# A change to a kernel

A Trainium2 kernel in Tile for eight cores. Each change is traced through the code before it is run; then its result is given, and at the end why.

## The inputs

From the reference program:

~~~python
D_MODEL = 1024
BATCH = 1
SEQ = 1024
DEPTH = 2
GRID_W = 64
CTX_LEN = 256
N_MIXERS = 2
EPS = 1e-6
D_RNN = 1024
RG_BLOCKS = 8
RG_BLOCK = D_RNN // RG_BLOCKS
CONV_W = 4
CONV_LEFT = 2
RG_C = 8.0
DA_HEADS = 8
DA_HEAD_DIM = D_MODEL // DA_HEADS // 2
ROPE_THETA = 10000.0
Q_BLOCK = 128
N_EXPERTS = 32
N_GROUPS = 4
EXPERTS_PER_GROUP = N_EXPERTS // N_GROUPS
TOP_K = 2
D_EXPERT = 512
MOE_BLOCK = 128
kernel_name = 'hybrid_rglru_diffattn_groupmoe_block'
_drawn_inputs = setup_float32
def setup_float32(seed: int = 0) -> dict:
    key = jax.random.key(0)
    ks = iter(jax.random.split(key, 40))
    f32 = jnp.float32
    nrm = lambda shape, sc: jax.random.normal(next(ks), shape, f32) * sc
    n_rg = (DEPTH + N_MIXERS - 1) // N_MIXERS
    n_da = DEPTH // N_MIXERS
    D = D_MODEL
    a8 = jax.random.uniform(next(ks), (n_rg, 2, D_RNN), f32, 0.9, 0.999)
    p = a8 ** (1.0 / RG_C)
    rg_lambda = jnp.log(p) - jnp.log1p(-p)
    return {
        'x': nrm((BATCH, SEQ, D), 1.0),
        'c': nrm((BATCH, D), 1.0),
        'ctx': nrm((BATCH, CTX_LEN, D), 1.0),
        'c_ctx': nrm((D,), 1.0),
        'w_mod': nrm((DEPTH, D, 6 * D), 0.5 * D ** -0.5),
        'b_mod': nrm((DEPTH, 6 * D), 0.02),
        'norm1_g': 1.0 + nrm((DEPTH, D), 0.05),
        'norm2_g': 1.0 + nrm((DEPTH, D), 0.05),
        'rg_w_in': nrm((n_rg, D, 2 * D_RNN), D ** -0.5),
        'rg_conv_w': nrm((n_rg, CONV_W, D_RNN), CONV_W ** -0.5),
        'rg_conv_b': nrm((n_rg, D_RNN), 0.02),
        'rg_gate_a_w': nrm((n_rg, 2, RG_BLOCKS, RG_BLOCK, RG_BLOCK), RG_BLOCK ** -0.5),
        'rg_gate_a_b': nrm((n_rg, 2, D_RNN), 0.02),
        'rg_gate_x_w': nrm((n_rg, 2, RG_BLOCKS, RG_BLOCK, RG_BLOCK), RG_BLOCK ** -0.5),
        'rg_gate_x_b': nrm((n_rg, 2, D_RNN), 0.02),
        'rg_lambda': rg_lambda,
        'rg_w_out': nrm((n_rg, D_RNN, D), D_RNN ** -0.5),
        'da_w_qkv': nrm((n_da, D, 3 * D), D ** -0.5),
        'da_lambda': nrm((n_da, 4, DA_HEAD_DIM), 0.1),
        'da_subln_g': 1.0 + nrm((n_da, 2 * DA_HEAD_DIM), 0.05),
        'da_w_o': nrm((n_da, D, D), D ** -0.5),
        'router_w': nrm((D, N_EXPERTS), D ** -0.5),
        'router_bias': nrm((N_EXPERTS,), 0.01),
        'moe_w_gate': nrm((DEPTH, N_EXPERTS, D, D_EXPERT), D ** -0.5),
        'moe_w_up': nrm((DEPTH, N_EXPERTS, D, D_EXPERT), D ** -0.5),
        'moe_w_down': nrm((DEPTH, N_EXPERTS, D_EXPERT, D), D_EXPERT ** -0.5),
        'final_g': 1.0 + nrm((D,), 0.05),
    }
def setup_float32(seed=0):
    import zlib
    import numpy as np
    out = dict(_drawn_inputs(seed))
    spreads = {}
    factors = {'rg_gate_a_b': 6.961, 'rg_gate_x_b': 4.724, 'da_subln_g': 4.146}
    for name, (base, spread) in spreads.items():
        noise = np.random.default_rng([zlib.crc32(name.encode()), seed]).standard_normal(out[name].shape)
        drawn = base * np.exp(spread * noise) if base else spread * noise
        out[name] = __import__('jax').numpy.asarray(drawn.astype(out[name].dtype))
    for name, factor in factors.items():
        out[name] = (out[name] * factor).astype(out[name].dtype)
    return out
def setup_inputs():
    return {k: jnp.asarray(v).astype(jnp.bfloat16) for k, v in setup_float32(0).items()}
~~~

## The kernel

This version passes the check below. Parts that the changes do not touch are left out, as marked.

~~~python
import math
import numpy as np
import ml_dtypes
import concourse.bass as bass
from concourse import mybir
BF = mybir.dt.bfloat16
F = mybir.dt.float32
HF = mybir.dt.float16
U32 = mybir.dt.uint32
I32 = mybir.dt.int32
A = mybir.ActivationFunctionType
O = mybir.AluOpType
X = mybir.AxisListType.X
# ... lines 14 to 21 stand in the diff
        "b_mod": (None, R8),
        "rg_conv_w": (None, None, R8),
        "rg_conv_b": (None, R8),
# ... lines 25 to 30 left out
def rope_np():
    t = np.arange(1024)
    inv = 1.0 / (10000.0 ** (np.arange(16, dtype=np.float32) / 16))
    ang = np.stack([t // 64, t % 64], -1).astype(np.float32)[:, :, None] * inv
    ang = np.broadcast_to(ang[:, :, None, :], (1024, 2, 2, 16)).reshape(1024, 64)
    c, s = np.cos(ang).T, np.sin(ang).T
    cs = np.concatenate([np.concatenate([c, c], 0), np.concatenate([s, s], 0)], 1)
    rot = np.zeros((128, 128), np.float32)
# ... lines 39 to 45 left out
def kernel(tc, ins, outs):
# ... lines 47 to 49 left out
    V, S, G, T = nc.vector, nc.scalar, nc.gpsimd, nc.tensor
    ident_np = np.eye(128, dtype=np.float32)
    tri_np = np.triu(np.ones((128, 128), np.float32))
    cs_np, rot_np = rope_np()
    cb = nc.inline_tensor(np.concatenate([ident_np, tri_np, np.ones((128, 128), np.float32), rot_np], 1).astype(bf), name="cbf")
    cf = nc.inline_tensor(ident_np, name="cidf")
    ccs = nc.inline_tensor(cs_np.astype(bf), name="crope")
    p_i = np.arange(128, dtype=np.float32)
    cols = [np.stack([r * 160 + p_i, np.ones(128)], 1) for r in range(8)]
    cols += [np.stack([(g * 4 + p_i // 32) * 160 + 128 + p_i % 32, np.ones(128)], 1) for g in range(2)]
# ... lines 60 to 78 stand in the diff
    ozc = nc.inline_tensor(oz_np.astype(bf), name="ozc")
    htab = [nc.dram_tensor("htab0", [1280, 1024], BF), nc.dram_tensor("htab1", [1024, 1024], BF)]
    yt_ = [nc.dram_tensor("ytab%d" % h, [1280, 512], BF) for h in range(2)]
    ytab = [[t_[:] for t_ in yt_], [t_[0:1024, :] for t_ in yt_]]
    def exch(outap, inap, kind, pat):
        with tc.collective(replica_groups=RG, shared_outs=[outap], sems=1) as cc:
            inc = cc.remote_dma_broadcast_einops(outap, inap, remote_sem=cc.sems[0], **{kind: pat})
            cc.wait_inc(cc.sems[0], inc, acquire=[outap])
    def pools(stack, **kw):
        g = tc.tile_pool(**kw)
        p = g.__enter__()
        stack.append(g)
# ... lines 91 to 95 left out
    identb, trib, onesb, rotb = (cbt[:, i * 128:(i + 1) * 128] for i in range(4))
    identf = P.tile([128, 128], F, name="identf")
    ch = P.tile([128, 772], HF, name="ch")
    dmy = P.tile([128, 2], F, name="dmy")
# ... lines 100 to 106 stand in the diff
    xo = P.tile([128, 8, 160], F, name="xo")
    rw = P.tile([128, 8, 32], BF, name="rw")
    rbias = P.tile([128, 32], BF, name="rbias")
# ... lines 110 to 114 left out
    PS = pools(EPs, name="PSE", bufs=2, space=bass.MemoryType.PSUM)
    EN = mybir.EngineType
    rows = Ep.tile([28, 128], BF, name="rows")
# ... lines 118 to 131 left out
    G.memset(zr[:], 0.0)
    xt_ = {}
    def load_mod(l):
        nc.sync.dma_start(out=wmod[l][:], in_=ins["w_mod"][l].rearrange("(k p) f -> p k f", p=128))
    def load_win(h):
        nc.sync.dma_start(out=win[:, :, h * 128:h * 128 + 128], in_=ins["rg_w_in"][0].rearrange("(k p) f -> p k f", p=128)[:, :, bass.ds(pid * 128 + 1024 * h, 128)])
# ... lines 138 to 140 left out
    def proc_x(t, act):
        tp = PS.tile([128, 8, 128], BF, name="tpx", tag="tp")
# ... lines 143 to 166 left out
        S.dma_start(out=rows[a:a + n, :], in_=src)
    for a, n, src in rl2[:2]:
        S.dma_start(out=rows2[a:a + n, :], in_=src)
    for a, n, src in rl2[2:]:
        G.dma_start(out=rows2[a:a + n, :], in_=src)
    S.dma_start(out=lv[:], in_=ins["da_lambda"][:].broadcast_to([128, 4, 64]))
    S.dma_start(out=cm[:], in_=cmf[:])
    S.dma_start(out=identf[:], in_=cf[:])
# ... lines 175 to 290 left out
    def row_rstd(ci):
        o, n = CH[ci]
        t0, tn = o // 128, n // 128
        rp = PS.tile([128, 512], F, name="rps", tag="tp")
# ... lines 295 to 314 left out
        mp = PS.tile([128, 512], F, name="cps", tag="mm", bufs=4)
# ... lines 316 to 319 left out
    for ci in (2, 0, 1):
# ... lines 321 to 323 left out
    for ci in (2, 0, 1):
# ... lines 325 to 348 left out
    def chain(i):
        if len(wl) >= 2:
            tc.add_manual_dep(i.ins, wl[-2].ins.name, mybir.DependencyInfo(mybir.DependencyClass.Sync, mybir.DependencyReason.DATA), reason="at most two large loads in flight")
# ... lines 352 to 354 left out
    for t_ in yt_:
# ... lines 356 to 363 left out
        for ci in ((2, 0, 1), (2, 1, 0))[d]:
            o, n = CH[ci]
            mp = PS.tile([128, 512], F, name="gps", tag="mm", bufs=4)
# ... lines 367 to 377 left out
    big = Ep.tile([128, 4, 1280], F, name="hbig", tag="xT")
# ... lines 379 to 398 left out
    at, b = ats[0], tis[0]
    for o, n in parts:
        G.tensor_tensor(b[:, o:o + n], b[:, o:o + n], trs[0][:, o:o + n], op=O.mult)
    at, b = ats[1], tis[1]
# ... lines 403 to 407 left out
    at, b = ats[0], tis[0]
# ... lines 409 to 418 left out
    def warm(psp, tag, bufs, w, r, cnt, wp=None):
        if wp is None:
            wp = psp.tile([128, 512], F, name="warm", tag=tag, bufs=bufs)
        n_ = int(np.prod(r.shape[1:]))
        o_ = wp[:, 0:n_] if len(r.shape) == 2 else wp[:, 0:n_].rearrange("p (a b) -> p a b", b=r.shape[-1])
        for _ in range(cnt):
            T.matmul(o_, w, r, start=True, stop=True)
# ... lines 426 to 428 left out
    SEG = [(0, 128, 0), (128, 32, 1)]
# ... lines 430 to 437 left out
    def residual(op_fn, l, m, segs, pool, psp, tag, bufs, pre, nxt=None):
        n = segs[-1][0] + segs[-1][1]
        rp = psp.tile([128, 160], F, name="rp", tag=tag, bufs=bufs)
        S.activation(dmy[:, 0:1], pre, A.Sqrt, bias=epst, scale=0.0)
        for kk in range(8):
            op = op_fn(kk)
            for (o, nn, c) in segs:
                V.scalar_tensor_tensor(xo[:, kk, o:o + nn], op[:, o:o + nn], mv(l, m, c)[:, kk:kk + 1], xo[:, kk, o:o + nn], op0=O.mult, op1=O.add)
            sq = pool.tile([128, 160], BF, name="rsq", bufs=3)
            S.activation(sq[:, 0:n], xo[:, kk, 0:n], A.Square)
            T.matmul(rp[:, 0:n], onesb, sq[:, 0:n], start=(kk == 0), stop=(kk == 7))
        rs = P.tile([128, 160], F, name="rs", bufs=1)
        S.activation(rs[:, 0:n], rp[:, 0:n], A.Sqrt, bias=epst, scale=1.0 / 1024)
        ri = P.tile([128, 160], F, name="ri", bufs=1)
        V.reciprocal(ri[:, 0:n], rs[:, 0:n])
        if nxt is not None:
            S.activation(dmy[:, 1:2], rs[:, 0:1], nxt, scale=0.0)
        return ri
    def mm_out(w, z, n, psp, tag, bufs):
        def fn(kk):
            op = psp.tile([128, 160], F, name="ops", tag=tag, bufs=bufs)
            for k in range(8):
                T.matmul(op[:, 0:n], w[:, k, kk * 128:(kk + 1) * 128], z[:, k, 0:n], start=(k == 0), stop=(k == 7))
            return op
        return fn
    def normmod(pool, rs, l, mshift, gv, segs, h):
        n = segs[-1][0] + segs[-1][1]
        t1 = pool.tile([128, 8, 160], F, name="nm_t1", tag="nm_t1")
        gsh = [(gsc(pool, l, mshift + 1, gv, c, "nm_g%d" % c), mv(l, mshift, c)) for (_, _, c) in segs]
        for hf in range(2):
            ks = slice(hf * 4, hf * 4 + 4)
            V.tensor_tensor(t1[:, ks, 0:n], xo[:, ks, 0:n], rs[:, 0:n].unsqueeze(1).broadcast_to([128, 4, n]), op=O.mult)
            for (o, nn, c) in segs:
                gs, sh = gsh[c]
                for k in range(hf * 4, hf * 4 + 4):
                    if c == 0 and k % 4:
                        V.tensor_scalar(h[:, k, o:o + nn], t1[:, k, o:o + nn], gs[:, k:k + 1], sh[:, k:k + 1], op0=O.mult, op1=O.add)
                    elif c == 0:
                        S.activation(h[:, k, o:o + nn], t1[:, k, o:o + nn], A.Identity, bias=sh[:, k:k + 1], scale=gs[:, k:k + 1])
                    elif k % 2 == 0:
                        S.activation(h[:, k, o:o + nn], t1[:, k, o:o + nn], A.Identity, bias=sh[:, k:k + 1], scale=gs[:, k:k + 1])
# ... lines 479 to 486 stand in the diff
        falls = pool.tile([128, 8, 2], BF, name="falls")
# ... lines 488 to 494 stand in the diff
                op = comb(kk)
                V.scalar_tensor_tensor(xo[:, kk, 0:128], op[:, 0:128], mv(1, 5, 0)[:, kk:kk + 1], xo[:, kk, 0:128], op0=O.mult, op1=O.add)
                V.tensor_scalar(ft[:, kk, :], xo[:, kk, 0:128], fing[:, kk:kk + 1], None, op0=O.mult)
                sq = pool.tile([128, 128], BF, name="fsq", bufs=2)
# ... lines 499 to 505 stand in the diff
                    V.reciprocal(fst[:, 1:2], fst[:, 0:1])
                    V.tensor_copy(frs[:, 0:1], fst[:, 1:2])
                    V.tensor_tensor(frs[:, 1:2], fst[:, 1:2], frs[:, 0:1], op=O.subtract)
                    incs[2] = cc.remote_dma_broadcast_einops(falls[:], frs[:], remote_sem=cc.sems[2], repeat="R p f -> S p R f")
                if kk % 4 == 3:
                    S.copy(fr[:, h, :], tp[:])
                    incs[h] = cc.remote_dma_broadcast_einops(fall[:, h], fr[:, h], remote_sem=cc.sems[h], repeat="R p f -> S p R f")
            cc.wait_inc(cc.sems[0], incs[0], acquire=[fall[:, 0]])
            cc.wait_inc(cc.sems[2], incs[2], acquire=[falls[:]])
            cc.wait_inc(cc.sems[1], incs[1], acquire=[fall[:, 1]])
        V.tensor_tensor(rst[:], falls[:, :, 0], falls[:, :, 1], op=O.add)
        dst = outs[0][0].rearrange("(r p) (h f) -> p h r f", p=128, h=2)
        for h in range(2):
            for r in range(8):
                if r % 3 == 1:
                    S.activation(fall[:, h, r], fall[:, h, r], A.Copy, scale=rst[:, r:r + 1])
                else:
                    V.tensor_scalar(fall[:, h, r], fall[:, h, r], rst[:, r:r + 1], None, op0=O.mult)
                if r % 4 == 3:
                    nc.sync.dma_start(out=dst[:, h, r - 3:r + 1], in_=fall[:, h, r - 3:r + 1])
    def moe(l, rs, wg, wu, wd, side, mid=None):
        ctx = l == 0
        ns = 2 if ctx else 1
        n = 160 if ctx else 128
        segs = SEG[:ns]
        nt = 8 * ns
        w_ = slice(0, ns)
        ms, m2s, m3s = [], [], []
        M = pools(ms, name="M%d" % l, bufs=1, side=side)
# ... lines 535 to 540 stand in the diff
        h2l = M2.tile([128, 8, 128 * ns], BF, name="h2l")
        if ctx:
            G.memset(h2b[:, :, 160:256], 0.0)
            G.memset(h2l[:, :, 160:256], 0.0)
        normmod(M2, rs, l, 3, n2g, segs, h2)
        for hf in range(2):
            ks = slice(hf * 4, hf * 4 + 4)
            S.copy(h2b[:, ks, 0:n], h2[:, ks, 0:n])
# ... lines 549 to 562 stand in the diff
        gs4 = M.tile([128, 2, 4], F, name="gs4")
        gm = M.tile([128, 2], F, name="gm")
        m8 = M.tile([128, 2, 8], F, name="m8")
# ... lines 566 to 570 left out
        with tc.collective(replica_groups=RG, shared_outs=[htab[l][:], infa[:]], sems=ns + 2) as cc:
            incs = [None, None]
            def send(si, f0, f1, sem):
                o, nn, c = segs[si]
                return cc.remote_dma_broadcast_einops(tab[:, o:o + nn, f0:f1], rowsb[0:nn, si, f0:f1], remote_sem=sem, repeat="R p f -> S R p f")
            if ctx:
                incs[1] = send(1, 0, 1024, cc.sems[1])
            incx = send(0, 0, 512, cc.sems[ns + 1])
            for si in range(ns):
                for hi_, hx_ in enumerate((h2b, h2l)):
                    for k in range(8):
                        T.matmul(lg[:, si, :], hx_[:, k, si * 128:(si + 1) * 128], rw[:, k, :], start=(hi_ == 0 and k == 0), stop=(hi_ == 1 and k == 7))
            S.activation(sg[:, w_], lg[:, w_], A.Sigmoid)
            V.tensor_tensor(ss[:, w_], sg[:, w_], rbias[:].unsqueeze(1).broadcast_to([128, ns, 32]), op=O.add)
            for si in range(ns):
# ... lines 586 to 588 left out
            V.tensor_reduce(gm[:, w_], gs4[:, w_], axis=X, op=O.max)
            V.tensor_tensor(gs4[:, w_], gs4[:, w_], gm[:, w_].unsqueeze(2).broadcast_to([128, ns, 4]), op=O.is_lt)
            V.scalar_tensor_tensor(ss[:, w_].rearrange("p s (g e) -> p (s g) e", g=4), gs4[:, w_].rearrange("p s g -> p (s g)").unsqueeze(2).broadcast_to([128, 4 * ns, 8]),
                                   -1e30, ss[:, w_].rearrange("p s (g e) -> p (s g) e", g=4), op0=O.mult, op1=O.add)
            for si in range(ns):
                V.max(m8[:, si], ss[:, si])
            for si in range(ns):
                V.max_index(e8[:, si], m8[:, si], ss[:, si])
            V.tensor_copy(e8f[:, w_], e8[:, w_, 0:2])
            V.tensor_tensor(oh[:, w_].rearrange("p s k e -> p (s k) e"), iota32.unsqueeze(1).broadcast_to([128, 2 * ns, 32]),
                            e8f[:, w_].rearrange("p s k -> p (s k)").unsqueeze(2).broadcast_to([128, 2 * ns, 32]), op=O.is_equal)
            V.tensor_tensor(msk[:, 0], oh[:, 0, 0], oh[:, 0, 1], op=O.add)
# ... lines 601 to 607 stand in the diff
                T.matmul(cps[:, ns, :], onesb, msk[:, 1, :], start=False, stop=True)
                T.matmul(cps[:, 1, :], onesb, msk[:, 0, :], start=True, stop=False)
                T.matmul(cps[:, 1, :], trib, msk[:, 1, :], start=False, stop=True)
            V.tensor_tensor(info[:, w_], cps[:, w_], msk[:, w_], op=O.mult)
            V.tensor_copy(info[:, ns, :], cps[:, ns, :])
            inci = cc.remote_dma_broadcast_einops(infa[:, :, 0:32 * nw], info[:, 0:nw, :].rearrange("p a b -> p (a b)"), remote_sem=cc.sems[ns], repeat="R p f -> S p R f")
            incs[0] = send(0, 512, 1024, cc.sems[0])
            cc.wait_inc(cc.sems[ns], inci, acquire=[infa[:]])
            if ctx:
                cc.wait_inc(cc.sems[1], incs[1], acquire=[tab[:, 128:160, :]])
            cc.wait_inc(cc.sems[ns + 1], incx, acquire=[tab[:, 0:128, 0:512]])
# ... lines 619 to 621 left out
        M3 = pools(m3s, name="MB%d" % l, bufs=1, side=side)
# ... lines 623 to 628 left out
        for si in range(ns):
            V.tensor_reduce(w8[:, si], w32[:, si].rearrange("p (g c) -> p c g", c=8), axis=X, op=O.add)
        V.tensor_reduce(wsum[:, w_], w8[:, w_], axis=X, op=O.add)
        V.reciprocal(wsum[:, w_], wsum[:, w_])
        V.tensor_tensor(w8b[:, w_], w8[:, w_], wsum[:, w_].unsqueeze(2).broadcast_to([128, ns, 8]), op=O.mult)
        ordered = tc.manual_schedule(engines={mybir.EngineType.DVE, mybir.EngineType.PE})
        ordered.__enter__()
        sel = M.tile([128, 8, nw, 4], F, name="sel")
        V.tensor_copy(sel[:], infa[:, :, 0:32 * nw].rearrange("p r (w j c) -> p r w j c", w=nw, c=8)[:, :, :, :, bass.ds(pid, 1)].rearrange("p r w j o -> p r w (j o)"))
# ... lines 638 to 656 stand in the diff
            sv = src[:].rearrange("p (r w) j -> p r w j", w=ns)
# ... lines 658 to 701 stand in the diff
                for j in range(w):
                    T.matmul(ips[:, j, :], oht[:, j * 128:(j + 1) * 128], tcol[:, 2 * t:2 * t + 2], start=(t == 0 and j == 0), stop=(t == nt2 - 1 and j == w - 1))
            isb = M.tile([128, 4, 2], F, name="isb", bufs=2)
            gi = M.tile([128, 4], U32, name="gi" + nm)
            V.tensor_copy(gi[:, 0:w], ips[:, 0:w, 0])
            V.tensor_copy(isb[:, 0:w], ips[:, 0:w])
            return isb, gi
        def scat_rows(isb, w, nm):
            tf = M.tile([128, 4], F, name="tf", bufs=2)
            V.tensor_scalar(tf[:, 0:w], isb[:, 0:w, 1], -8192.0, 8192.0, op0=O.mult, op1=O.add)
            V.tensor_tensor(tf[:, 0:w], tf[:, 0:w], isb[:, 0:w, 0], op=O.add)
            sci = M.tile([128, 4], U32, name="sci" + nm)
            V.tensor_copy(sci[:, 0:w], tf[:, 0:w])
            return sci
# ... lines 716 to 823 stand in the diff
                tail(h)
# ... lines 825 to 845 stand in the diff
            g.__exit__(None, None, None)
        return rs2
    rs = residual(mm_out(wout, zo, 160, PS, "mm", 4), 0, 2, SEG, Ep, PS, "rp", 1, zT[:, 7, 0:1], A.Sigmoid)
# ... lines 849 to 861 left out
    Ap = pools(at_s, name="A", bufs=1)
    PA = pools(at_s, name="PA", bufs=1, space=bass.MemoryType.PSUM)
    wo = Ap.tile([128, 8, 1024], BF, name="wo")
    h1 = Ap.tile([128, 8, 160], BF, name="h1")
    hT = Ap.tile([128, 2, 8, 4, 160], BF, name="hTall")
    normmod(Ap, rs, 1, 0, n1g, SEG, h1)
    with tc.collective(replica_groups=RG, shared_outs=[hT[:, 0], hT[:, 1]], sems=2) as cc:
        ri = [cc.remote_dma_broadcast_einops(hT[:, h].rearrange("p r k t -> p r (k t)"), h1[:, 4 * h:4 * h + 4].rearrange("p k t -> p (k t)"), remote_sem=cc.sems[h], repeat="R p f -> S p R f") for h in range(2)]
        for h in range(2):
            cc.wait_inc(cc.sems[h], ri[h], acquire=[hT[:, h]])
    G.tensor_copy(wo[0:1, 0, 0:1], hT[0:1, 1, 0, 0, 0:1])
    nc.sync.dma_start(out=wo[:], in_=ins["da_w_o"][0].rearrange("(k p) f -> p k f", p=128))
# ... lines 874 to 916 left out
    for q4 in range(4):
        dst, fA, isq, o = (kb, kA, False, q4 * 512) if q4 < 2 else (qb, qA, True, (q4 - 2) * 512)
        mp = KQ[q4]
        rp = PA.tile([128, 512], F, name="rotps", tag="st", bufs=2)
# ... lines 921 to 1004 left out
    for it in range(NQ + 3):
# ... lines 1006 to 1011 left out
    tp = PA.tile([128, 2, 1024], BF, name="otp", tag="s", bufs=2)
# ... lines 1013 to 1027 left out
~~~

## The check

Each version is built for the chip and then run in the instruction-level simulator with its race detector on. The run must end, and the outputs must be finite and agree with the reference within bounds. A version can fail by a data race, a semaphore race, a deadlock, NaN or inf, wrong values, a read of memory that it has not written, or a refusal by the build. The simulator fills memory that was never written with NaN and refuses most reads of bytes that still belong to an earlier tile. Tile gives a tile its slot at its first write; tiles of one tag take their slots in the order in which the code first writes them, while other ready work may be reordered; a deadlock over slots is found when the kernel is built.

## Change 1, to the kernel above

~~~diff
--- before.py
+++ after.py
@@ -14,8 +14,9 @@
 RG = [list(range(8))]
 R8 = ("core_a", "core_b", "hbm")
 EPS = 1e-6
-NOV = 9
-NS = 3
+NB = 4
+WS = 128 * NB - 1
+NW = -(-1280 // WS)
 def input_shard_spec():
     return {
         "w_mod": (None, None, R8),
@@ -60,19 +61,15 @@
     cols += [np.stack([r * 128 + p_i, np.ones(128)], 1) for r in range(8)]
     sh_np = np.zeros((128, 224), np.float32)
     sh_np[np.arange(32), 96 + np.arange(32)] = 1.0
-    ch_np = np.concatenate([np.broadcast_to(np.arange(1, 513, dtype=np.float32)[None], (128, 512))] + cols + [sh_np], 1)
+    ch_np = np.concatenate([np.broadcast_to(np.where(np.arange(512) < WS, np.arange(1, 513), -1).astype(np.float32)[None], (128, 512))] + cols + [sh_np], 1)
     chf = nc.inline_tensor(ch_np.astype(np.float16), name="chf")
     cm_np = np.zeros((128, 128), np.float32)
     cm_np[:, 0:32] = np.arange(32)[None]
-    cm_np[:, 32:64] = (np.arange(32) % 8 != 0).astype(np.float32)[None]
-    cm_np[:, 64:68] = (np.arange(4) * 128)[None]
-    cm_np[:, 68:77] = (np.arange(1, 10) * 128)[None]
-    cm_np[:, 77:86] = np.arange(9)[None]
     cm_np[:, 86] = EPS
     cm_np[:, 87] = 1.0
     cm_np[:, 99] = -0.5
+    cm_np[:, 100:100 + NW] = (np.arange(NW) * WS)[None]
     cm_np[0:32, 88] = 1.0
-    cm_np[:, 89:99] = (np.arange(10) * 128)[None]
     cmf = nc.inline_tensor(cm_np, name="cmf")
     oz_np = np.zeros((64, 1280), np.float32)
     oz_np[0] = 1.0
@@ -100,7 +97,7 @@
     cm = P.tile([128, 128], F, name="cm")
     iota512 = ch[:, 0:512]
     shf = ch[:, 548:772]
-    iota32, segm, j128, m128, i9 = cm[:, 0:32], cm[:, 32:64], cm[:, 64:68], cm[:, 68:77], cm[:, 77:86]
+    iota32 = cm[:, 0:32]
     epst = cm[:, 86:87]
     vecT = P.tile([128, 96], F, name="vecT")
     mod = [P.tile([128, 48, 2], F, name="mod%d" % l) for l in range(2)]
@@ -479,8 +476,8 @@
                     else:
                         G.tensor_scalar(h[:, k, o:o + nn], t1[:, k, o:o + nn], gs[:, k:k + 1], sh[:, k:k + 1], op0=O.mult, op1=O.add)
     def last(comb, pool, psp, pre):
-        ft = pool.tile([128, 8, 128], BF, name="ft", tag="xg", bufs=4 + NS)
-        fr = pool.tile([128, 2, 512], BF, name="fr", tag="xg", bufs=4 + NS)
+        ft = pool.tile([128, 8, 128], BF, name="ft")
+        fr = pool.tile([128, 2, 512], BF, name="fr")
         fall = pool.tile([128, 2, 8, 512], BF, name="fall", tag="hT")
         fst = pool.tile([128, 2], F, name="fst")
         frs = pool.tile([128, 2], BF, name="frs")
@@ -488,7 +485,7 @@
         rst = pool.tile([128, 8], F, name="rst")
         S.activation(dmy[:, 0:1], pre, A.Sqrt, bias=epst, scale=0.0)
         with tc.collective(replica_groups=RG, shared_outs=[fall[:], falls[:]], sems=3) as cc:
-            rp = psp.tile([128, 160], F, name="rp", tag="mm")
+            rp = psp.tile([128, 160], F, name="rp", tag="up0")
             incs = [None] * 3
             for kk in range(8):
                 h = kk // 4
@@ -499,7 +496,7 @@
                 S.activation(sq[:], xo[:, kk, 0:128], A.Square)
                 T.matmul(rp[:, 0:1], sq[:], onesb[:, 0:1], start=(kk == 0), stop=(kk == 7))
                 if kk % 4 == 0:
-                    tp = psp.tile([128, 512], BF, name="ftp", tag="ty", bufs=3)
+                    tp = psp.tile([128, 512], BF, name="ftp", tag="up1")
                 T.transpose(tp[:, (kk % 4) * 128:(kk % 4 + 1) * 128], ft[:, kk, :], identb)
                 if kk == 7:
                     S.activation(fst[:, 0:1], rp[:, 0:1], A.Sqrt, bias=epst, scale=1.0 / 1024)
@@ -535,6 +532,7 @@
         PM = pools(ms, name="PM%d" % l, bufs=1, space=bass.MemoryType.PSUM)
         gps = [PM.tile([128, 512], F, name="gp%d" % i) for i in range(2)]
         ups = [PM.tile([128, 512], F, name="up%d" % i) for i in range(2)]
+        yps = [PM.tile([128, 512], F, name="yq%d" % i) for i in range(2)]
         M2 = pools(m2s, name="MA%d" % l, bufs=1, side=side)
         h2 = M2.tile([128, 8, 160], F, name="h2f")
         h2b = M2.tile([128, 8, 128 * ns], BF, name="h2b")
@@ -549,14 +547,14 @@
             V.tensor_tensor(h2l[:, ks, 0:n], h2[:, ks, 0:n], h2b[:, ks, 0:n], op=O.subtract)
         rowsb = M2.tile([128, 2, 1024], BF, name="rowsb")
         for si, (o, nn, c) in reversed(list(enumerate(segs))):
-            tp = PM.tile([128, 8, 128], BF, name="tpr", tag="ty", bufs=3)
+            tp = PM.tile([128, 8, 128], BF, name="tpr", tag="ty", bufs=2)
             for k in range(8):
                 T.transpose(tp[0:nn, k, :], h2b[:, k, o:o + nn], identb)
             (V.tensor_copy if si else S.copy)(rowsb[0:nn, si, :].rearrange("p (k d) -> p k d", k=8), tp[0:nn])
         infa = M.tile([128, 8, 96], BF, name="infa")
         nw = ns + 1
         tab = htab[l][:].rearrange("(r t) f -> r t f", r=8)
-        lg = PM.tile([128, 2, 32], F, name="lg", tag="mm")
+        lg = PM.tile([128, 2, 32], F, name="lg", tag="ty", bufs=2)
         sg = M.tile([128, 2, 32], F, name="sg")
         ss = M.tile([128, 2, 32], F, name="ss")
         g8 = M.tile([128, 2, 4, 8], F, name="g8")
@@ -601,7 +599,7 @@
             if ctx:
                 V.scalar_tensor_tensor(msk[:, 1], oh[:, 1, 0], 1.0, oh[:, 1, 1], op0=O.mult, op1=O.add)
                 V.tensor_scalar(msk[:, 1], msk[:, 1], cm[:, 88:89], None, op0=O.mult)
-            cps = PM.tile([128, 3, 32], F, name="cps", tag="mm")
+            cps = PM.tile([128, 3, 32], F, name="cps", tag="ty", bufs=2)
             T.matmul(cps[:, 0, :], trib, msk[:, 0, :], start=True, stop=True)
             T.matmul(cps[:, ns, :], onesb, msk[:, 0, :], start=True, stop=not ctx)
             if ctx:
@@ -638,19 +636,14 @@
         cnt = M.tile([128, 4, 8], F, name="cnt")
         V.tensor_copy(cnt[:], sel[:, :, ns, :].rearrange("p r j -> p j r"))
         inc = M.tile([128, 4, 8], F, name="inc")
-        V.tensor_tensor_scan(inc[:].rearrange("p j r -> p (j r)"), segm, cnt[:].rearrange("p j r -> p (j r)"), 0.0, O.mult, O.add)
+        V.tensor_tensor_scan(inc[:].rearrange("p j r -> p (j r)"), cm[:, 87:88].broadcast_to([128, 32]), cnt[:].rearrange("p j r -> p (j r)"), 0.0, O.mult, O.add)
         exc = M.tile([128, 8, 4], F, name="exc")
         V.tensor_tensor(exc[:], inc[:].rearrange("p j r -> p r j"), cnt[:].rearrange("p j r -> p r j"), op=O.subtract)
         code = sel[:, :, 0:ns, :]
         pos = M.tile([128, nt, 4], F, name="pos")
         V.tensor_tensor(pos[:].rearrange("p (r w) j -> p r w j", w=ns), code, exc[:].unsqueeze(2).broadcast_to([128, 8, ns, 4]), op=O.add)
-        on = M.tile([128, nt, 4], F, name="on")
-        V.tensor_scalar(on[:].rearrange("p (r w) j -> p r (w j)", w=ns), code.rearrange("p r w j -> p r (w j)"), 0.5, None, op0=O.is_gt)
-        lo = M.tile([128, nt, 4], F, name="lo")
-        V.scalar_tensor_tensor(lo[:], pos[:], 128.5, on[:], op0=O.is_lt, op1=O.mult)
         pj = M.tile([128, nt, 4], F, name="pj")
-        V.tensor_tensor(pj[:], pos[:], j128.unsqueeze(1).broadcast_to([128, nt, 4]), op=O.add)
-        V.tensor_tensor(pj[:], pj[:], lo[:], op=O.mult)
+        V.scalar_tensor_tensor(pj[:].rearrange("p (r w) j -> p r (w j)", w=ns), code.rearrange("p r w j -> p r (w j)"), 0.5, pos[:].rearrange("p (r w) j -> p r (w j)", w=ns), op0=O.is_gt, op1=O.mult)
         nt2 = 10 if ctx else 8
         def pack(src, nm):
             col = M.tile([128, nt2], F, name=nm)
@@ -658,44 +651,32 @@
             V.tensor_reduce(col[:, 0:8], sv[:, :, 0, :], axis=X, op=O.add)
             if ctx:
                 cx = M.tile([128, 8], HF, name=nm + "c")
-                with nc.allow_low_precision("slot numbers up to 1152 are exact in fp16"):
+                with nc.allow_low_precision("slot numbers up to 1280 are exact in fp16"):
                     V.tensor_reduce(cx[:], sv[:, :, 1, :], axis=X, op=O.add)
-                cp = PM.tile([128, 2], F, name=nm + "p", tag="mm")
+                cp = PM.tile([128, 2], F, name=nm + "p", tag="ty", bufs=2)
                 for q in range(4):
                     T.matmul(cp[:], shf[:, 96 - 32 * q:224 - 32 * q], cx[:].rearrange("p (g q) -> p q g", q=4)[:, q], start=(q == 0), stop=(q == 3))
                 V.tensor_copy(col[:, 8:10], cp[:])
             return col
         slot = pack(pj, "slot")
         tcol = ch[:, 512:532] if ctx else ch[:, 532:548]
-        def gather(gcol, tag="xg", bufs=4 + NS):
-            xg = M3.tile([128, 1024], BF, name="xg", tag=tag, bufs=bufs)
-            G.indirect_dma_start(out=xg[:], out_offset=None, in_=htab[l][:], in_offset=bass.IndirectOffsetOnAxis(ap=gcol, axis=0))
+        big = M3.tile([128, 16, 1024], BF, name="big", tag="big")
+        xgT = big[:, 0:8, :]
+        G.memset(xgT[:, :, 512:1024], 0.0)
+        hT = M3.tile([128, 4, 2048], BF, name="hT", tag="hT")
+        yT = M3.tile([128, 8, 1024], BF, name="yT")
+        def gather(gcol, b):
+            xg = big[:, 8 + b]
+            G.indirect_dma_start(out=xg, out_offset=None, in_=htab[l][:], in_offset=bass.IndirectOffsetOnAxis(ap=gcol, axis=0))
             return xg
         def trans(xg, dst, eng=V.tensor_copy):
-            tp = PM.tile([128, 8, 128], BF, name="tpg", tag="ty", bufs=3)
+            tp = PM.tile([128, 8, 128], BF, name="tpg", tag="ty", bufs=2)
             for k in range(8):
                 T.transpose(tp[:, k, :], xg[:, k * 128:(k + 1) * 128], identb)
             eng(dst, tp[:])
-        scat = [[], []]
-        yrs = {}
-        def down(lhs, scol, wdj, halves=(0, 1), last=False):
-            for hf in halves:
-                yr = M3.tile([128, 512], BF, name="yr", tag="yrx" if last else "xg", bufs=2 if last else 4 + NS)
-                yp = PM.tile([128, 512], F, name="yp", tag="ty", bufs=3)
-                for f in range(4):
-                    T.matmul(yp[:], lhs(f), wdj(f, hf), start=(f == 0), stop=(f == 3))
-                yrs["n"] = yrs.get("n", 0) + 1
-                (S.copy if yrs["n"] % 2 else V.tensor_copy)(yr[:], yp[:])
-                sc_ = G.indirect_dma_start(out=ytab[l][hf], out_offset=bass.IndirectOffsetOnAxis(ap=scol, axis=0), in_=yr[:], in_offset=None, oob_is_err=False)
-                if not last:
-                    for o_ in scat[hf]:
-                        tc.declare_no_dep(sc_.ins, o_.ins.name, reason="the blocks' rows are disjoint")
-                    scat[hf].append(sc_)
-        def flat(ap):
-            return ap.rearrange("p o f -> p (o f)")
         PEe, DVe = mybir.EngineType.PE, mybir.EngineType.DVE
         def onehot(col, w, nm):
-            ips = PM.tile([128, 4, 2], F, name=nm, tag="mm")
+            ips = PM.tile([128, 4, 2], F, name=nm, tag="ty", bufs=2)
             for t in range(nt2):
                 oht = M.tile([128, 512], HF, name="oht", bufs=4)
                 V.tensor_scalar(oht[:, 0:128 * w], iota512[:, 0:128 * w], col[:, t:t + 1], None, op0=O.is_equal)
@@ -716,108 +697,116 @@
         def index(col, w, nm):
             isb, gi = onehot(col, w, nm)
             return gi, scat_rows(isb, w, nm)
-        isb1, gi = onehot(slot, 4, "ips")
-        xg = [gather(gi[:, j:j + 1]) for j in range(4)]
-        ovt = M.tile([128, 4, 9], F, name="ovt")
-        V.tensor_tensor(ovt[:], inc[:, :, 7:8].broadcast_to([128, 4, 9]), m128.unsqueeze(1).broadcast_to([128, 4, 9]), op=O.is_gt)
-        ov = M.tile([128, 4], F, name="ov")
-        V.tensor_reduce(ov[:], ovt[:], axis=X, op=O.add)
-        oinc = M.tile([128, 4], F, name="oinc")
-        V.tensor_tensor_scan(oinc[:], cm[:, 87:88].broadcast_to([128, 4]), ov[:], 0.0, O.mult, O.add)
-        obase = M.tile([128, 4], F, name="obase")
-        V.tensor_tensor(obase[:], oinc[:], ov[:], op=O.subtract)
-        V.tensor_scalar(obase[:], obase[:], 128.0, -128.0, op0=O.mult, op1=O.add)
-        V.tensor_tensor(on[:], on[:], lo[:], op=O.subtract)
-        V.tensor_tensor(pos[:], pos[:], obase[:].unsqueeze(1).broadcast_to([128, nt, 4]), op=O.add)
-        V.tensor_tensor(pos[:], pos[:], on[:], op=O.mult)
-        ovs = pack(pos, "ovs")
-        xgT = M3.tile([128, 8, 2048], BF, name="xgT", tag="xgT")
-        hT = M3.tile([128, 4, 2048], BF, name="hT", tag="hT")
-        isb2, g2 = onehot(ovs, NS, "ips2")
-        xo2 = [gather(g2[:, i:i + 1]) for i in range(NS)]
-        jt = M.tile([128, 9], F, name="jt")
-        jt3 = M.tile([128, 3, 9], F, name="jt3")
-        V.tensor_tensor(jt3[:], i9.unsqueeze(1).broadcast_to([128, 3, 9]), oinc[:, 0:3].unsqueeze(2).broadcast_to([128, 3, 9]), op=O.is_ge)
-        V.tensor_reduce(jt[:], jt3[:].rearrange("p j i -> p i j"), axis=X, op=O.add)
-        cti = M.tile([128, 24], I32, name="cti")
-        V.tensor_copy(cti[:, 0:9], jt[:])
-        V.tensor_copy(cti[:, 9:10], oinc[:, 3:4])
-        nj = M.tile([128, 4], F, name="nj")
-        ov128 = M.tile([128, 4], F, name="ov128")
-        V.tensor_scalar(nj[:], obase[:], -1.0, 128.0 * NS - 128.0, op0=O.mult, op1=O.add)
-        V.tensor_scalar(nj[:], nj[:], 0.0, None, op0=O.max)
-        V.tensor_scalar(ov128[:], ov[:], 128.0, None, op0=O.mult)
-        V.tensor_tensor(nj[:], nj[:], ov128[:], op=O.min)
-        V.tensor_scalar(nj[:], nj[:], 128.0, None, op0=O.add)
-        V.tensor_tensor(nj[:], nj[:], inc[:, :, 7], op=O.min)
-        V.tensor_scalar(cti[:, 10:14], nj[:], 1.0, None, op0=O.max)
-        V.tensor_scalar(ov128[:], ov128[:], -1.0, 512.0, op0=O.mult, op1=O.add)
-        V.tensor_tensor(jt3[:], jt3[:], ov128[:, 0:3].unsqueeze(2).broadcast_to([128, 3, 9]), op=O.mult)
-        V.tensor_reduce(jt[:], jt3[:].rearrange("p j i -> p i j"), axis=X, op=O.add)
-        V.tensor_tensor(cti[:, 14:14 + NS], jt[:, 0:NS], cm[:, 90:90 + NS], op=O.add)
-        sci = scat_rows(isb1, 4, "1")
-        s2i = scat_rows(isb2, NS, "2")
-        for t_ in gps + ups:
+        cti = M.tile([128, 16], I32, name="cti")
+        def extents(base, nm):
+            en = M.tile([128, 5], F, name="en" + nm)
+            nn_ = M.tile([128, 4], F, name="nn" + nm)
+            zz = M.tile([128, 4], F, name="zz" + nm)
+            ci = M.tile([128, 8], I32, name="ci" + nm)
+            V.memset(en[:, 0:1], 0.0)
+            if base is None:
+                V.tensor_scalar(en[:, 1:5], inc[:, :, 7], float(WS), None, op0=O.min)
+            else:
+                V.tensor_scalar(en[:, 1:5], inc[:, :, 7], base, 0.0, op0=O.subtract, op1=O.max)
+                V.tensor_scalar(en[:, 1:5], en[:, 1:5], float(WS), None, op0=O.min)
+            V.tensor_tensor(nn_[:], en[:, 1:5], en[:, 0:4], op=O.subtract)
+            V.tensor_scalar(zz[:], nn_[:], 0.5, float(WS), op0=O.is_lt, op1=O.mult)
+            V.tensor_scalar(ci[:, 0:4], nn_[:], 1.0, None, op0=O.max)
+            V.tensor_tensor(ci[:, 4:8], en[:, 0:4], zz[:], op=O.max)
+            return ci
+        why = "clamped to the window above"
+        def offs(ci, ety):
+            return nc.values_load_multi_w_load_instructions(ci[0:1, 4:8], engines=(ety,), min_val=0, max_val=512, skip_runtime_bounds_check_because=why)[1]
+        def regs(ci):
+            nv = nc.values_load_multi_w_load_instructions(ci[0:1, 0:4], engines=(PEe,), min_val=1, max_val=512, skip_runtime_bounds_check_because=why)[1]
+            sr = [T.shape_register(j) for j in range(4)]
+            T.move_shape(sr, [[(1, v)] for v in nv])
+            return sr
+        isb1, gi = onehot(slot, NB, "ips")
+        xg = [gather(gi[:, j:j + 1], j) for j in range(NB)]
+        ci1 = extents(None, "1")
+        tot = M.tile([128, 1], I32, name="tot")
+        V.tensor_copy(tot[:], inc[:, 3, 7:8])
+        sci = scat_rows(isb1, NB, "1")
+        G.memset(yT[:, :, 0:512], 0.0)
+        for t_ in gps + ups + yps:
             tc.keep_in_program_order(S.activation(t_[:], iota512, A.Copy, scale=0.0))
         dw = M.tile([128, 8, 160], BF, name="dw")
         for si, (o, nn, c) in enumerate(segs):
             G.tensor_tensor(dw[0:nn, :, o:o + nn], identb[0:nn, 0:nn].unsqueeze(1).broadcast_to([nn, 8, nn]), w8b[0:nn, si].unsqueeze(2).broadcast_to([nn, 8, nn]), op=O.mult)
-        for j in range(4):
-            trans(xg[j], xgT[:, :, j * 512:j * 512 + 128], S.copy)
         ordered.__exit__(None, None, None)
-        rd = nc.values_load_multi_w_load_instructions(cti[0:1, 14:14 + NS], engines=(DVe, mybir.EngineType.Activation), min_val=128, max_val=1920, skip_runtime_bounds_check_because="128 (i + 1) plus at most three times 512")[1]
-        nvs = nc.values_load_multi_w_load_instructions(cti[0:1, 10:14], engines=(PEe,), min_val=1, max_val=512, skip_runtime_bounds_check_because="clamped to 1..128 (NS + 1) above")[1]
-        srs = [nc.tensor.shape_register(j) for j in range(4)]
-        nc.tensor.move_shape(srs, [[(1, nv)] for nv in nvs])
-        nov = nc.values_load(cti[0:1, 9:10], min_val=0, max_val=9, skip_runtime_bounds_check_because="a sum of block counts that the token count bounds")
-        with tc.If(nov > NS):
-            with tc.For_i(NS, NOV) as it:
-                ovi = M.tile([128, nt2], F, name="ovi")
-                V.tensor_scalar(ovi[:], ovs[:], cm[:, bass.ds(it + 89, 1)], None, op0=O.subtract)
-                jx = nc.values_load(cti[0:1, bass.ds(it, 1)], engines=(PEe,), min_val=0, max_val=3)
-                g3, s3 = index(ovi, 1, "ips3")
-                xgx = M3.tile([128, 8, 128], BF, name="xgx", tag="xgr", bufs=2)
-                trans(gather(g3[:, 0:1], "xgr", 2), xgx[:])
-                sgx = M3.tile([128, 4, 128], F, name="sgx", tag="sgm", bufs=2)
-                hx = M3.tile([128, 4, 128], BF, name="hx")
-                for w, ps in ((wg, gps[0]), (wu, ups[0])):
-                    for f in range(4):
-                        for k in range(8):
-                            T.matmul(ps[:, f * 128:(f + 1) * 128], flat(w[:, bass.ds(jx, 1), k, f * 128:(f + 1) * 128]), xgx[:, k, :], start=(k == 0), stop=(k == 7))
-                S.activation(sgx[:].rearrange("p a b -> p (a b)"), gps[0][:], A.Silu)
-                V.tensor_tensor(hx[:].rearrange("p a b -> p (a b)"), sgx[:].rearrange("p a b -> p (a b)"), ups[0][:], op=O.mult)
-                down(lambda f: hx[:, f, :], s3[:, 0:1], lambda f, hf: flat(wd[:, bass.ds(jx, 1), f, hf * 512:(hf + 1) * 512]), last=True)
-        for i in range(NS):
-            trans(xo2[i], xgT[:, :, bass.ds(rd[i], 128)], S.copy if i == 1 else V.tensor_copy)
-        def gateup(j):
+        def xe(j):
+            return big[:, 8 + 4 * ((j - 1) % 2):12 + 4 * ((j - 1) % 2), :].rearrange("p a (b c) -> p (a b) c", c=512) if j else xgT[:, :, 0:512]
+        def take(j, dv, gv):
+            V.tensor_copy(xe(j)[:, :, 0:256], xgT[:, :, bass.ds(dv[j], 256)])
+            G.tensor_copy(xe(j)[:, :, 256:512], xgT[:, :, bass.ds(gv[j] + 256, 256)])
+        def gateup(j, sr, then=None):
             for f in range(4):
                 gp, up = gps[f % 2], ups[f % 2]
                 for w, ps in ((wg, gp), (wu, up)):
                     for k in range(8):
-                        T.matmul(ps[:].shape_from_register(srs[j]), w[:, j, k, f * 128:(f + 1) * 128], xgT[:, k, j * 512:(j + 1) * 512].shape_from_register(srs[j]), start=(k == 0), stop=(k == 7))
+                        T.matmul(ps[:].shape_from_register(sr[j]), w[:, j, k, f * 128:(f + 1) * 128], xe(j)[:, k, :].shape_from_register(sr[j]), start=(k == 0), stop=(k == 7))
                 sgm = M3.tile([128, 512], F, name="sgm", bufs=2)
                 S.activation(sgm[:], gp[:], A.Silu)
                 V.tensor_tensor(hT[:, f, j * 512:(j + 1) * 512], sgm[:], up[:], op=O.mult)
-        def down_s(j, halves=(0, 1)):
-            down(lambda f: hT[:, f, j * 512:j * 512 + 128], sci[:, j:j + 1], lambda f, hf: wd[:, j, f, hf * 512:(hf + 1) * 512], halves)
-        hos = []
+                if then is not None:
+                    then(f)
+        def down(j, c, sr, cr, yp):
+            for f in range(4):
+                T.matmul(yp[:].shape_from_register(sr[j]), wd[:, j, f, c * 128:(c + 1) * 128], hT[:, f, j * 512:(j + 1) * 512].shape_from_register(sr[j]), start=(f == 0), stop=(f == 3))
+            (S.copy if c % 2 else V.tensor_copy)(yT[:, c, bass.ds(cr[c % 2][j], 512)], yp[:])
+        scat = [[], []]
+        def rows_out(h, sc, loop=False):
+            for b in range(NB):
+                tp = PM.tile([128, 4, 128], BF, name="tpy", tag="ty", bufs=2)
+                for c in range(4):
+                    T.transpose(tp[:, c, :], yT[:, 4 * h + c, b * 128:(b + 1) * 128], identb)
+                yr = M3.tile([128, 512], BF, name="yr", tag="yrx" if loop else "yr", bufs=2 if loop else 4)
+                (S.copy if b % 2 else V.tensor_copy)(yr[:], tp[:].rearrange("p a b -> p (a b)"))
+                sc_ = G.indirect_dma_start(out=ytab[l][h], out_offset=bass.IndirectOffsetOnAxis(ap=sc[:, b:b + 1], axis=0), in_=yr[:], in_offset=None, oob_is_err=False)
+                if not loop:
+                    for o_ in scat[h]:
+                        tc.declare_no_dep(sc_.ins, o_.ins.name, reason="the blocks' rows are disjoint")
+                    scat[h].append(sc_)
+        ACe, POe = mybir.EngineType.Activation, mybir.EngineType.Pool
+        nov = nc.values_load(tot[0:1, 0:1], min_val=0, max_val=1280, skip_runtime_bounds_check_because="at most every token")
+        with tc.If(nov > WS):
+            with tc.For_i(1, NW) as it:
+                wsl = M.tile([128, nt2], F, name="wsl")
+                V.tensor_scalar(wsl[:], slot[:], cm[:, bass.ds(it + 100, 1)], None, op0=O.subtract)
+                g3, s3 = index(wsl, NB, "ips3")
+                ci3 = extents(cm[:, bass.ds(it + 100, 1)], "3")
+                pr3, cr3, gr3 = regs(ci3), (offs(ci3, DVe), offs(ci3, ACe)), offs(ci3, POe)
+                for b in range(NB):
+                    trans(gather(g3[:, b:b + 1], 4 + b), xgT[:, :, b * 128:(b + 1) * 128])
+                for j in range(4):
+                    if j:
+                        take(j, cr3[0], gr3)
+                    gateup(j, pr3)
+                for h in range(2):
+                    for j in range(4):
+                        for c in range(4 * h, 4 * h + 4):
+                            down(j, c, pr3, cr3, yps[c % 2])
+                    rows_out(h, s3, True)
+        pr = regs(ci1)
+        for b in range(NB):
+            trans(xg[b], xgT[:, :, b * 128:(b + 1) * 128], S.copy if b % 2 else V.tensor_copy)
+        cr, gr = (offs(ci1, DVe), offs(ci1, ACe)), offs(ci1, POe)
+        for j in (1, 2):
+            take(j, cr[0], gr)
         for j in range(4):
-            gateup(j)
+            if j == 3:
+                take(j, cr[0], gr)
+            gateup(j, pr, (lambda c: down(j - 1, c, pr, cr, yps[c % 2])) if j else None)
             if j == 0 and mid:
                 mid(hT[0:1, 0, 0:1])
-            if j:
-                down_s(j - 1, (0,))
-        for i in range(NS):
-            ho = M3.tile([128, 4, 128], BF, name="ho", bufs=NS)
-            V.tensor_copy(ho[:], hT[:, :, bass.ds(rd[i], 128)])
-            hos.append(ho)
-        jr = nc.values_load_multi_w_load_instructions(cti[0:1, 0:NS], engines=(PEe,), min_val=0, max_val=3, skip_runtime_bounds_check_because="a count of three comparisons")[1]
+        ybk = yps + gps + ups
         def tail(h):
             for j in range(4) if h else (3,):
-                down_s(j, (h,))
-            for i in range(NS):
-                down(lambda f: hos[i][:, f, :], s2i[:, i:i + 1], lambda f, hf: flat(wd[:, bass.ds(jr[i], 1), f, hf * 512:(hf + 1) * 512]), (h,))
-        yb = M3.tile([128, 2, 8, 1024], BF, name="yb", tag="xgT")
+                for c in range(4):
+                    down(j, 4 * h + c, pr, cr, ybk[(j * 4 + c) % 6])
+            rows_out(h, sci)
+        yb = M3.tile([128, 2, 8, 1024], BF, name="yb", tag="big")
         with tc.collective(replica_groups=RG, shared_outs=[yb[:]], sems=2) as cc:
             ri = []
             for h in range(2):
@@ -825,21 +814,21 @@
                 yv = ytab[l][h].rearrange("(s t) f -> s t f", s=8)
                 ri.append(sum(cc.remote_dma_broadcast_einops(yb[0:nn, si, :, h * 512:(h + 1) * 512], yv[:, o:o + nn, :], remote_sem=cc.sems[h], rearrange="R S p f -> S p R f")
                               for si, (o, nn, c) in enumerate(segs)))
-            warm(PM, "mm", 1, onesb, hT[:, 3, 1536:2048], 8, gps[0])
+            warm(PM, "mm", 1, onesb, big[:, 0, 0:512], 8, gps[0])
             for h in range(2):
                 cc.wait_inc(cc.sems[h], ri[h], acquire=[yb[0:nn, si, :, h * 512:(h + 1) * 512] for si, (o, nn, c) in enumerate(segs)])
         def comb(kd):
             if kd == 4:
                 warm(PM, "mm", 1, onesb, yb[:, 0, 7, 0:512], 8, gps[0])
-            op = PM.tile([128, 160], F, name="cmb", tag="ty", bufs=3)
+            op = PM.tile([128, 160], F, name="cmb", tag="ty", bufs=2)
             for si, (o, nn, c) in enumerate(segs):
                 for r in range(8):
                     T.matmul(op[:, o:o + nn], yb[0:nn, si, r, kd * 128:(kd + 1) * 128], dw[0:nn, r, o:o + nn], start=(r == 0), stop=(r == 7))
             return op
         if ctx:
-            rs2 = residual(comb, l, 5, segs, M, PM, "mm", 1, hos[NS - 1][:, 3, 127:128])
+            rs2 = residual(comb, l, 5, segs, M, PM, "up0", 1, hT[:, 3, 2047:2048])
         else:
-            rs2 = last(comb, M3, PM, hos[NS - 1][:, 3, 127:128])
+            rs2 = last(comb, M3, PM, hT[:, 3, 2047:2048])
         for g in reversed(m3s):
             g.__exit__(None, None, None)
         for g in reversed(ms):
~~~

### Trace

1. Hunks in order.
   - Constants: `NB=4`, `WS=511`, `NW=3`.
   - Tables: `ch` column 511 becomes -1. `cm` columns 32–85 and 89–98 lose their tables; columns 100–102 become 0, 511, 1022.
   - `last`: `ft` and `fr` get own slots; `rp` moves to tag `up0`, `tp` to `up1`.
   - PSUM: `yps` is added; tag `mm` is dropped; `ty` goes from 3 to 2 buffers.
   - Ranks: the scan runs over all 32 counts, so the four experts share one compact numbering; `pj` follows it.
   - SBUF: `big`, `yT` and new `xg` views replace `xgT` and the `xg` ring.
   - Indices: `extents`, `offs` and `regs` replace the overflow-block arithmetic.
   - Compute: new `take`, `gateup`, `down`, `rows_out`, and a new `If`/`For_i` body.
   - Tail: `yb` takes tag `big`; `warm` reads `big`; `pre` reads `hT`.

2. PSUM. Before: gp0, gp1, up0, up1, mm and three ty, 8 banks. After: gp 2, up 2, yq 2, ty 2, again 8. Does `tag="up0"` open a ninth bank? `gps` are tiles from one line, live together with `bufs=1`, so the name must be the default tag. `up0` is therefore the bank of `ups[0]`. Its last use is in `tail(1)`, before `rp`'s first write. `up1` holds two `ftp` tiles in turn; the second waits for `S.copy(fr[:, 0], ...)` at kk=3, which needs nothing later. This closes.

3. `ty` with two buffers. The order is tpr, lg, cps, slotp, ips, tpg, tpy, cmb. `ips` needs an earlier slot back: `cps` is freed by `V.tensor_copy(info[:, ns, :], ...)` and slotp by `V.tensor_copy(col[:, 8:10], cp[:])`. The second precedes ips on the ordered DVE, and its PE producer precedes it on PE; the first comes before the ordered region and precedes ips by data, through `info`, `infa`, `sel` and `slot`. No cycle is found.

4. SBUF per partition. Removed: xg 7×2 KiB, xgr 4 KiB, hx 1 KiB, ho 3 KiB, about 22 KiB. Added: yT 16 KiB, yr 4 KiB, ft and fr 4 KiB, about 24 KiB. `big` is 16×1024×2 = 32 KiB, equal to the old xgT and to `yb` (2×8×1024×2). `yrx` stays. Growth is about 2 KiB less the dropped `on`, `lo` and small tiles. The total cannot be formed because pools are left out.

5. Ranks. `inc` is cumulative over (j, r), and `exc = inc - cnt`. With counts 80 per expert, expert 1 holds 81..160, and `inc[:, :, 7]` gives 80, 160, 240, 320. An unselected row gets 0. Can one token have two experts on this core? The group mask keeps one group, and the core owns one expert of each group, so the sum over j holds at most one number. Numbers to 1280 are exact in fp16. The scan's first operand is `cm[:, 87:88].broadcast_to([128, 32])`, which is 1.0.

6. First window. `iota512` is 1..511 then -1; slot 0 and positive slots never equal -1, so column 511 is empty. An empty column gathers row 0 and scatters to row 8192, which `oob_is_err=False` skips.

7. Offsets. `en` = 0, 80, 160, 240, 320; `ci[4:8]` = 0, 80, 160, 240. If an expert has no token, the count becomes 1 and the offset 511. The extreme read is `gv[j] + 256` with 511: columns 767..1022 of 1024. The extreme write of `yT` is 511..1022. Both are inside. Columns 512..1023 of `xgT` were set by `G.memset(xgT[:, :, 512:1024], 0.0)`, and 0..511 by four `trans` calls.

8. Does `down` overwrite a neighbour? It copies 512 columns of which only n_j are valid. Expert 0 writes 0..511, expert 1 then 80..591, expert 2 160..671, expert 3 240..751. Each later expert repairs the stale tail of the earlier one, and for each `c` the calls come in j order: `then` runs down(0), down(1), down(2), then `tail`; for h=1 `tail` loops j 0..3. The V or S choice depends on `c` alone. An empty expert writes from 511, a column that no slot matches. The order closes.

9. Stale PSUM columns: are they unwritten? `for t_ in gps + ups + yps` first writes zeros over 512 columns by `A.Copy, scale=0.0`; even -1×0 is finite. Later matmuls write only n_j columns; the rest stays finite, so `hT` and `yT` stay finite. `yT` 0..511 also has a memset. The Trainium skill's PSUM page says a first matmul clears bits over its bank but not data, which keeps those zeros readable.

10. `big` reuse. `xe(1)` is rows 8–11, the gathered `xg[0..3]`; all four `trans` are traced before `take(1)`. `xe(2)` is rows 12–15. `xe(3)` is rows 8–11 again, and `take(3)` follows gateup(1). Four rows of 1024 viewed as 8×512 match eight k chunks.

11. Operands. `cr[0]` is loaded for DVE and used by V; `cr[1]` for Activation, used by `S.copy` when c is odd; `gr` for Pool. G copies SBUF to SBUF only. PE shape registers get counts 1..511. `wd[:, j, f, c*128...]` against `hT` gives model dimension by token, and `rows_out` transposes four chunks into 512 columns, matching `ytab[l][h]`. Partitions come from dim 0.

12. The loop body. `gather(..., 4 + b)` uses rows 12–15, but `take(1)` writes rows 8–11, which hold the main `xg` gathered before the `If` and transposed after it. If the body runs, the main window reads clobbered rows: wrong values. Also `wsl` = slot - 511·it equals -1 for slot 510, matching column 511; the later main pass rewrites that row for it=1, but for it=2 slot 1021 is spoiled after its own iteration. Both need more than 511 assignments on one core.

13. Does `nov > WS` hold? Layer 0 has 1280×2/8 = 320 assignments per core on average, layer 1 has 256. Exceeding 511 needs 1.6 or 2.0 times the mean, over the sum of four experts from different groups. The router bias is 0.01; shared shift and residual parts skew experts, but four are summed. Exceeding is unlikely but not excluded by the printed lines.

14. `warm(... big[:, 0, 0:512] ...)` comes in code after sends into `yb`, which shares the slot. Does `yb` wait on a later reader? Release depends on all accessors of `big`, including warm. Warm needs only `onesb`, `big` and `gps[0]`, the latter after `tail(1)`, none of which needs `yb`. Ready work may be reordered, so warm can go first and the cost is delay. How the collective orders its body is not shown; no dependency from `yb` to warm is printed.

15. `pre` reads `hT[:, 3, 2047]`, written by gateup(3), f=3. `fall` under tag `hT` is 16 KiB like `hT` and follows that read.

16. Weighing. No fault was found on the path without overflow. The conditional fault is step 12 (wrong values if a core exceeds 511). The riskiest new access otherwise is `big` beneath `yb`, closed by the release over all accessors. The forecast is a pass, with the overflow branch as the main doubt.

Verdict before the run: it passes the check (chance of passing: 66 in 100).

### Result

The version passed the check.

## Why change 1 passed

A near version read memory that it had not written, or went out of bounds:

~~~text
concourse.bass_interp.WorkerFailure: Worker process crashed during simulation: 1 (exit code 1), 2 (exit code 1), 3 (exit code 1), 4 (exit code 1), 5 (exit code 1), 6 (exit code 1), 7 (exit code 1), 8 (exit code 1)
Worker 1 raised RuntimeError: Attempt to read data for psum tensor yp_2180 (id: 109) accessed memory that's potentially conflicting with
- tpg_1961 (line 672, id: 106)
(The other workers' errors are in this exception's `raised`, and on stderr.)
~~~

From that version to this one (the hunks that bear on the fault; 11 others are left out):

~~~diff
--- before.py
+++ after.py
@@ -533,4 +533,5 @@
         gps = [PM.tile([128, 512], F, name="gp%d" % i) for i in range(2)]
         ups = [PM.tile([128, 512], F, name="up%d" % i) for i in range(2)]
+        yps = [PM.tile([128, 512], F, name="yq%d" % i) for i in range(2)]
         M2 = pools(m2s, name="MA%d" % l, bufs=1, side=side)
         h2 = M2.tile([128, 8, 160], F, name="h2f")
@@ -729,5 +730,5 @@
         sci = scat_rows(isb1, NB, "1")
         G.memset(yT[:, :, 0:512], 0.0)
-        for t_ in gps + ups:
+        for t_ in gps + ups + yps:
             tc.keep_in_program_order(S.activation(t_[:], iota512, A.Copy, scale=0.0))
         dw = M.tile([128, 8, 160], BF, name="dw")
@@ -749,14 +750,14 @@
                 S.activation(sgm[:], gp[:], A.Silu)
                 V.tensor_tensor(hT[:, f, j * 512:(j + 1) * 512], sgm[:], up[:], op=O.mult)
-        def down(j, h, pr, cr):
-            for c in range(4 * h, 4 * h + 4):
-                yp = PM.tile([128, 512], F, name="yp", tag="ty", bufs=3)
-                for f in range(4):
-                    T.matmul(yp[:].shape_from_register(pr[j]), wd[:, j, f, c * 128:(c + 1) * 128], hT[:, f, j * 512:(j + 1) * 512].shape_from_register(pr[j]), start=(f == 0), stop=(f == 3))
-                (S.copy if c % 2 else V.tensor_copy)(yT[:, c, bass.ds(cr[c % 2][j], 512)], yp[:])
+                if then is not None:
+                    then(f)
+        def down(j, c, sr, cr, yp):
+            for f in range(4):
+                T.matmul(yp[:].shape_from_register(sr[j]), wd[:, j, f, c * 128:(c + 1) * 128], hT[:, f, j * 512:(j + 1) * 512].shape_from_register(sr[j]), start=(f == 0), stop=(f == 3))
+            (S.copy if c % 2 else V.tensor_copy)(yT[:, c, bass.ds(cr[c % 2][j], 512)], yp[:])
         scat = [[], []]
         def rows_out(h, sc, loop=False):
             for b in range(NB):
-                tp = PM.tile([128, 4, 128], BF, name="tpy", tag="ty", bufs=3)
+                tp = PM.tile([128, 4, 128], BF, name="tpy", tag="ty", bufs=2)
                 for c in range(4):
                     T.transpose(tp[:, c, :], yT[:, 4 * h + c, b * 128:(b + 1) * 128], identb)
@@ -785,5 +786,6 @@
                 for h in range(2):
                     for j in range(4):
-                        down(j, h, pr3, cr3)
+                        for c in range(4 * h, 4 * h + 4):
+                            down(j, c, pr3, cr3, yps[c % 2])
                     rows_out(h, s3, True)
         pr = regs(ci1)
@@ -813,5 +815,5 @@
                 ri.append(sum(cc.remote_dma_broadcast_einops(yb[0:nn, si, :, h * 512:(h + 1) * 512], yv[:, o:o + nn, :], remote_sem=cc.sems[h], rearrange="R S p f -> S p R f")
                               for si, (o, nn, c) in enumerate(segs)))
-            warm(PM, "mm", 1, onesb, hT[:, 3, 1536:2048], 8, gps[0])
+            warm(PM, "mm", 1, onesb, big[:, 0, 0:512], 8, gps[0])
             for h in range(2):
                 cc.wait_inc(cc.sems[h], ri[h], acquire=[yb[0:nn, si, :, h * 512:(h + 1) * 512] for si, (o, nn, c) in enumerate(segs)])
@@ -819,5 +821,5 @@
             if kd == 4:
                 warm(PM, "mm", 1, onesb, yb[:, 0, 7, 0:512], 8, gps[0])
-            op = PM.tile([128, 160], F, name="cmb", tag="ty", bufs=3)
+            op = PM.tile([128, 160], F, name="cmb", tag="ty", bufs=2)
             for si, (o, nn, c) in enumerate(segs):
                 for r in range(8):
~~~

The weakest place is the read of a whole PSUM bank after a matmul that writes only part of it. `down` runs `T.matmul(yp[:].shape_from_register(sr[j]), ...)`, which writes one expert's count of columns. It then copies all 512 columns: `(S.copy if c % 2 else V.tensor_copy)(yT[:, c, bass.ds(cr[c % 2][j], 512)], yp[:])`.

In the near version `yp` was a fresh tile of tag `ty`, sharing slots with `tpg`. The columns beyond the count still belonged to the earlier `tpg`, and the message names exactly that pair: a read of `yp` conflicting with `tpg`. The rule comes from the message and the check's text: the simulator refuses most reads of bytes that still belong to an earlier tile.

Here `yp` is never a rotating tile. `down` takes `yps[c % 2]` or `ybk[...]`, whose tags no earlier tile of the pool uses; `rp` and `ftp` take `up0` and `up1` only afterwards. `for t_ in gps + ups + yps:` writes all 512 columns of each beforehand with `A.Copy, scale=0.0`. Stale columns are therefore the same tile's finite values. The surplus columns copied to `yT` are overwritten by the copy of the next expert that holds a token, because j ascends for each `c`, or lie past the last slot. `gateup` reads `gp[:]` and `up[:]` under the same protection.

On a chip. No chip run of this version is shown, and a pass in the simulator leaves that open.

The trace in hindsight. The forecast was right. Step 9 decided it, with step 8 for the surplus columns; step 9 treated the unwritten columns as a NaN question and did not name ownership by an earlier tile.

Step 3 is incomplete in "The order is tpr, lg, cps, slotp, ips, tpg, tpy, cmb": it leaves out the `If` body, where `index` allocates another tile through `onehot` and whose `tpg` and `tpy` tiles come in code order before the main `tpg`.

Step 4's growth rested on a total that could not be formed; the result settles that space sufficed. Step 14 rested on unseen collective ordering; the result settles that it ends. Steps 12 and 13: the passing version still has that overflow fault by code; whether the body ran is not shown, so the pass says nothing for a core with more than 511 assignments.

To carry over. When a matmul's width comes from a shape register but its PSUM tile is read at full width, check that the same tile was fully written first.
